# A change to a kernel

A Trainium2 kernel in Tile. Each change is traced through the code before it is run; then its result is given, and at the end why.

## The inputs

From the reference program:

~~~python
D_MODEL = 1024
BATCH = 1
SEQ = 1024
DEPTH = 1
ATT_HEADS = 4
ATT_QK_DIM = 64
ATT_V_DIM = 2 * ATT_QK_DIM
ATT_WIDTH = ATT_HEADS * ATT_V_DIM
Q_BLOCK = 128
NEG_LOGIT = -1e30
REL_BUCKETS = 32
REL_MAX_DIST = 128
LRU_WIDTH = 512
LRU_BLOCKS = 8
LRU_BLOCK_W = LRU_WIDTH // LRU_BLOCKS
LRU_CONV = 4
LRU_C = 8.0
SC_WIDTH = 512
SC_CONV = 3
CF_WIDTH = 512
CF_CONV = 31
N_BRANCH = 4
BRANCH_WIDTH = 512
FFN_HIDDEN = -(-8 * D_MODEL // (3 * 256)) * 256
PLE_DIM = 256
EPS = 1e-6
IN_WIDTHS = (ATT_WIDTH, ATT_WIDTH, ATT_WIDTH,
             LRU_WIDTH, LRU_WIDTH,
             SC_WIDTH, SC_WIDTH, SC_WIDTH,
             CF_WIDTH, CF_WIDTH,
             N_BRANCH * D_MODEL)
IN_TOTAL = sum(IN_WIDTHS)
kernel_name = "hybrid_parallel_gated_mixers"
_first_inputs = setup_inputs
_narrow_inputs = setup_inputs
~~~

The reference program's inputs, by name, type and shape:

~~~text
x: float32 [1, 1024, 1024]
p: float32 [1, 1, 1024, 256]
rel_bias: float32 [32, 4]
g_pre_mix: float32 [1, 1024]
w_in: float32 [1, 1024, 9216]
att_lambda: float32 [1, 4, 64]
att_subnorm_g: float32 [1, 128]
lru_conv_w: float32 [1, 4, 512]
lru_conv_b: float32 [1, 512]
lru_wa: float32 [1, 8, 64, 64]
lru_ba: float32 [1, 8, 64]
lru_wx: float32 [1, 8, 64, 64]
lru_bx: float32 [1, 8, 64]
lru_lambda: float32 [1, 512]
sc_conv_w: float32 [1, 3, 512]
cf_conv_w: float32 [1, 31, 512]
cf_conv_b: float32 [1, 512]
cf_ln_g: float32 [1, 512]
cf_ln_b: float32 [1, 512]
gate_b: float32 [1, 4, 1024]
w_branch: float32 [1, 4, 512, 1024]
w_o: float32 [1, 1024, 1024]
g_post_mix: float32 [1, 1024]
g_pre_ffn: float32 [1, 1024]
w_ffn_in: float32 [1, 1024, 5632]
w_ffn_out: float32 [1, 2816, 1024]
g_post_ffn: float32 [1, 1024]
w_ple_in: float32 [1, 256, 1024]
g_ple: float32 [1, 1024]
w_ple_gate: float32 [1, 1024, 1024]
~~~

## The kernel

This version passes the check below. Parts that the changes do not touch are left out, as marked.

~~~python
import math
from contextlib import ExitStack
import numpy as np
import concourse.bass as bass
import concourse.tile as tile
from concourse import mybir
from concourse.masks import make_identity
from concourse._compat import with_exitstack
F32 = mybir.dt.float32
F32R = mybir.dt.float32r
AF = mybir.ActivationFunctionType
ALU = mybir.AluOpType
AX = mybir.AxisListType.X
P = 128
S = 1024
D = 1024
NK = D // P
NT = S // P
HF = 512
HEADS = 4
BW = 512
NB = BW // P
HID = 2816
CF_K = 31
LAG = 2
NF = HID // P
EPS = 1e-6
LAM_INIT = 0.8 - 0.6 * math.exp(0.0)
C_Q, C_K, C_V, C_LX, C_LG, C_SB, C_SC, C_SX, C_CA, C_CG, C_GATE = [512 * i for i in range(11)]
MASKED = -8e30
U_BUFS, T_BUFS, T2_BUFS, RAW_BUFS, W_BUFS = 38, 6, 8, 2, 2
@with_exitstack
def tile_hybrid_layer(ctx: ExitStack, tc: tile.TileContext, a):
    nc = tc.nc
    x = a["x"][0]
    w_in = a["w_in"][0]
    w_br = a["w_branch"][0]
    cpool = ctx.enter_context(tc.tile_pool(name="cpool", bufs=1))
    up = ctx.enter_context(tc.tile_pool(name="up", bufs=U_BUFS))
    tp = ctx.enter_context(tc.tile_pool(name="tp", bufs=T_BUFS))
    t2 = ctx.enter_context(tc.tile_pool(name="t2", bufs=T2_BUFS))
    wp = ctx.enter_context(tc.tile_pool(name="wp", bufs=W_BUFS))
    gp = ctx.enter_context(tc.tile_pool(name="gp", bufs=2))
    sp = ctx.enter_context(tc.tile_pool(name="sp", bufs=4))
    dram = ctx.enter_context(tc.tile_pool(name="dram", bufs=1, space=bass.MemoryType.DRAM))
    serial = [0]
    def nm(s):
        serial[0] += 1
        return f"{s}_{serial[0]}"
    def utile(shape, dt, s):
        return up.tile(shape, dt, tag="u", name=nm(s))
    def ttile(n, s):
        return tp.tile([P, n], F32, tag="t", name=nm(s))
    def t2tile(s, dt=F32, shape=None):
        return t2.tile(shape or [P, HF], dt, tag="t2", name=nm(s))
    def stile(n, s):
        return sp.tile([P, n], F32, tag=f"s{n}", name=nm(s))
    def split(dst_hi, dst_lo, src):
        nc.scalar.activation(dst_hi, src, AF.Copy)
        nc.vector.tensor_sub(dst_lo, src, dst_hi.bitcast(F32))
    ident = cpool.tile([P, P], F32, name="ident")
    make_identity(nc, ident)
    eps_t = cpool.tile([P, 1], F32, name="eps_t")
    nc.vector.memset(eps_t, EPS)
    warm = cpool.tile([P, 1], F32, name="warm")
    nc.scalar.activation(warm, eps_t, AF.Sqrt)
    def bcast(ap, n, s):
        g = utile([P, n], F32, s)
        nc.scalar.dma_start(g, ap.broadcast_to([P, n]))
        return g
    def rms_scale(ss, n):
        r = stile(1, "rms")
        nc.scalar.activation(r, ss, AF.Sqrt, scale=1.0 / n, bias=eps_t)
        o = stile(1, "rstd")
        nc.vector.reciprocal(o, r)
        return o
    def sumsq(src, junk):
        ss = stile(1, "ss")
        nc.scalar.activation(junk, src, AF.Square, accum_out=ss)
        return ss
    class HalfT:
        def __init__(self, s):
            self.hi = [[utile([P, 2, HF], F32R, s + "h") for _ in range(4)] for _ in range(2)]
            self.lo = [[utile([P, 2, HF], F32R, s + "l") for _ in range(4)] for _ in range(2)]
        def part(self, tab, k, c0, n):
            h = c0 // HF
            return tab[h][k // 2][:, k % 2, c0 - h * HF:c0 - h * HF + n]
        def his(self, k, c0, n):
            return self.part(self.hi, k, c0, n)
        def los(self, k, c0, n):
            return self.part(self.lo, k, c0, n)
    def transpose_in(pool, tag, src, dst, t):
        h, c0 = t // 4, (t % 4) * P
        for b in range(2):
            ps = pool.tile([P, HF], F32, tag=tag, name=nm("tr"))
            for j in range(4):
                k = 4 * b + j
                nc.tensor.transpose(ps[:, j * P:(j + 1) * P], src[:, k * P:(k + 1) * P], ident)
            v = ps.rearrange("p (g j c) -> p g j c", g=2, j=2)
            for g in range(2):
                hi = dst.hi[h][2 * b + g][:, :, c0:c0 + P]
                lo = dst.lo[h][2 * b + g][:, :, c0:c0 + P]
                split(hi, lo, v[:, g])
    def load_w(src, nk=NK):
        raw = wp.tile([P, NK, P], F32, tag="raw", name=nm("raw"), bufs=RAW_BUFS)
        nc.sync.dma_start(raw[:, :nk, :], src.rearrange("(k p) c -> p k c", p=P))
        hi = wp.tile([P, NK, P], F32R, tag="whi", name=nm("whi"))
        lo = wp.tile([P, NK, P], F32R, tag="wlo", name=nm("wlo"))
        split(hi[:, :nk, :], lo[:, :nk, :], raw[:, :nk, :])
        return hi, lo
    def load_row(src, shape):
        raw = wp.tile(shape, F32, tag="raw", name=nm("raw"), bufs=RAW_BUFS)
        nc.sync.dma_start(raw, src)
        hi = utile(shape, F32R, "rwh")
        lo = utile(shape, F32R, "rwl")
        split(hi, lo, raw)
        return hi, lo
    def mm3(ps, triples, start=True, stop=True):
        n = len(triples)
        for i, (lh, ll, rh, rl) in enumerate(triples):
            nc.tensor.matmul(ps, lhsT=lh, rhs=rh, start=start and i == 0, stop=False)
            nc.tensor.matmul(ps, lhsT=lh, rhs=rl, start=False, stop=False)
            nc.tensor.matmul(ps, lhsT=ll, rhs=rh, start=False, stop=stop and i == n - 1)
    def run(steps):
        for f in steps:
            f()
    psA = ExitStack()
    pmm = psA.enter_context(tc.tile_pool(name="pmmA", bufs=2, space=bass.MemoryType.PSUM))
    pta = psA.enter_context(tc.tile_pool(name="ptaA", bufs=2, space=bass.MemoryType.PSUM))
    psc = psA.enter_context(tc.tile_pool(name="pscA", bufs=2, space=bass.MemoryType.PSUM))
    ed = dram.tile([S, D], F32, name="ed")
    def embed():
        steps = []
        def group(ts, cs):
            pe = pmm.tile([P, HF], F32, tag="mm", name=nm("pe"))
            mm3(pe, [(pT[k][0][:, ts], pT[k][1][:, ts], wpi[k][0][:, cs], wpi[k][1][:, cs]) for k in range(2)])
            e = t2tile("e")
            nc.scalar.activation(e, pe, AF.Copy)
            nc.scalar.dma_start(ed[ts, cs], e)
        wpi = [load_row(a["w_ple_in"][0][k * P:(k + 1) * P, :], [P, D]) for k in range(2)]
        pT = [(utile([P, S], F32R, "pTh"), utile([P, S], F32R, "pTl")) for _ in range(2)]
        for t in range(0, NT, 2):
            pt = t2tile("pt").rearrange("p (u c) -> p u c", u=2)
            nc.sync.dma_start(pt, a["p"][0, 0, t * P:(t + 2) * P, :].rearrange("(u p) c -> p u c", p=P))
            ps = psc.tile([P, HF], F32, tag="sc", name=nm("trp"))
            for k in range(2):
                for u in range(2):
                    nc.tensor.transpose(ps[:, (2 * k + u) * P:(2 * k + u + 1) * P], pt[:, u, k * P:(k + 1) * P], ident)
            for k in range(2):
                s = slice(t * P, (t + 2) * P)
                split(pT[k][0][:, s], pT[k][1][:, s], ps[:, 2 * k * P:(2 * k + 2) * P])
        for t in range(NT):
            ts = slice(t * P, (t + 1) * P)
            for c in range(2):
                cs = slice(c * HF, (c + 1) * HF)
                steps.append(lambda ts=ts, cs=cs: group(ts, cs))
        return steps
    v_hi, v_lo = {}, {}
    def load_v(b):
        c = C_V + b * 256
        return [load_row(w_in[q * 512:(q + 1) * 512, c:c + 256].rearrange("(k p) c -> p k c", p=P), [P, 4, 256])
                for q in range(2)]
    def proj_v(b, t, wv):
        if t % 4 == 0:
            v_hi[b, t // 4] = utile([P, 4, 256], F32R, "vh")
            v_lo[b, t // 4] = utile([P, 4, 256], F32R, "vl")
        ps = pmm.tile([P, HF], F32, tag="mm", name=nm("pv"))
        mm3(ps[:, 0:256], [(hT.his(k, t * P, P), hT.los(k, t * P, P), wv[k // 4][0][:, k % 4, :],
                            wv[k // 4][1][:, k % 4, :]) for k in range(NK)])
        split(v_hi[b, t // 4][:, t % 4, :], v_lo[b, t // 4][:, t % 4, :], ps[:, 0:256])
    def proj(col, evac):
        w = []
        ps = {}
        def step(h, part):
            if not w:
                w.extend(load_w(w_in[:, col:col + P]))
            hi, lo = w
            if part == 0:
                ps[h] = pmm.tile([P, HF], F32, tag="mm", name=nm("pz"))
            ks = range(part * 4, part * 4 + 4)
            mm3(ps[h], [(hi[:, k, :], lo[:, k, :], hT.his(k, h * HF, HF), hT.los(k, h * HF, HF)) for k in ks],
                part == 0, part == 1)
            if part == 1:
                evac(h, ps[h])
        return [lambda h=h, part=part: step(h, part) for h in range(2) for part in range(2)]
    def proj_qk(h):
        qs, kh, kl = [None] * 2, [None] * 2, [None]
        own = (slice(0, 64), slice(64, P))
        def evac_q(half, ps):
            s = slice(half * HF, (half + 1) * HF)
            for m in range(2):
                if half == 0:
                    qs[m] = utile([P, S], F32R, "qs")
                r, o = own[m], own[1 - m]
                nc.scalar.activation(qs[m][r, s], ps[r], AF.Copy)
                nc.vector.tensor_sub(qs[m][o, s], ps[r], qs[m][r, s].bitcast(F32))
        def evac_k(half, ps):
            s = slice(half * HF, (half + 1) * HF)
            for m in range(2):
                if half == 0:
                    kh[m] = utile([P, S], F32R, "kh")
                    if m == 1:
                        kl[0] = utile([P, S], F32R, "kl")
            for m in range(2):
                r, o = own[m], own[1 - m]
                nc.scalar.activation(kh[m][r, s], ps[r], AF.Copy)
                nc.scalar.activation(kh[m][o, s], ps[r], AF.Copy)
                nc.vector.tensor_sub(kl[0][r, s], ps[r], kh[m][r, s].bitcast(F32))
        return (qs, kh, kl), proj(C_Q + h * P, evac_q) + proj(C_K + h * P, evac_k)
    def attention(h, qk, fill):
        q_st, k_hi, k_lo = qk
        oall = utile([P, NT, P], F32, "oall")
        s1a = stile(8, "s1a")
        ssa = stile(8, "ssa")
        fill = list(fill)
        n_fill, n_done = len(fill), 0
        def scores(i):
            W = (i + 1) * P
            near = min(W, 256)
            qs = slice(i * P, (i + 1) * P)
            def score(ps, m, c0, c1):
                r = slice(m * 64, (m + 1) * 64)
                nc.tensor.matmul(ps, lhsT=q_st[m][:, qs], rhs=k_hi[m][:, c0:c1], start=True, stop=False)
                nc.tensor.matmul(ps, lhsT=q_st[m][r, qs], rhs=k_lo[0][r, c0:c1], start=False, stop=True)
            b8 = bias8[:, h, 256 - near:256]
            ss = stile(1, "sums")
            pm = []
            def soft(row, mx, m):
                p = ttile(S, "prob")
                nc.scalar.activation(p[:, :W], row, AF.Exp, bias=mx, scale=0.125,
                                     accum_out=s1a[:, i:i + 1] if m == 0 else ss)
                pm.append(p)
            if W <= HF:
                sc = psc.tile([P, 2, HF], F32, tag="sc", name=nm("sc"))
                for m in range(2):
                    score(sc[:, m, :W], m, 0, W)
                nv = sc[:, :, W - near:W]
                nc.vector.tensor_add(nv, nv, b8[:, None, :].broadcast_to([P, 2, near]))
                mx = stile(2, "mx")
                nc.vector.tensor_reduce(mx, sc[:, :, :W], axis=AX, op=ALU.max)
                nc.vector.tensor_scalar(mx, mx, -0.125, None, op0=ALU.mult)
                for m in range(2):
                    soft(sc[:, m, :W], mx[:, m:m + 1], m)
            else:
                for m in range(2):
                    sc = psc.tile([P, 2, HF], F32, tag="sc", name=nm("sc"))
                    score(sc[:, 0, S - W:HF], m, 0, W - HF)
                    score(sc[:, 1, :], m, W - HF, W)
                    row = sc.rearrange("p b c -> p (b c)")[:, S - W:S]
                    nc.vector.tensor_add(row[:, W - near:W], row[:, W - near:W], b8)
                    mx = stile(1, "mx")
                    nc.vector.tensor_reduce(mx, row, axis=AX, op=ALU.max)
                    nc.vector.tensor_scalar(mx, mx, -0.125, None, op0=ALU.mult)
                    soft(row, mx, m)
            rs = stile(1, "rs")
            nc.vector.reciprocal(rs, ss)
            ratio = stile(1, "ratio")
            nc.vector.tensor_scalar(ratio, rs, s1a[:, i:i + 1], neglam, op0=ALU.mult, op1=ALU.mult)
            nc.vector.scalar_tensor_tensor(pm[0][:, :W], in0=pm[1][:, :W], scalar=ratio, in1=pm[0][:, :W],
                                           op0=ALU.mult, op1=ALU.add)
            return pm[0]
        def turn(i, p):
            out = []
            for g0 in range(0, i + 1, 4):
                n = min(4, i + 1 - g0)
                ps = pta.tile([P, HF], F32, tag="ta", name=nm("ptr"))
                for j in range(n):
                    nc.tensor.transpose(ps[:, j * P:(j + 1) * P], p[:, (g0 + j) * P:(g0 + j + 1) * P], ident)
                th = t2tile("pth", F32R)
                tl = t2tile("ptl", F32R)
                split(th[:, :n * P], tl[:, :n * P], ps[:, :n * P])
                out += [(th[:, j * P:(j + 1) * P], tl[:, j * P:(j + 1) * P]) for j in range(n)]
            return out
        def weigh(i, pt):
            av = pta.tile([P, HF], F32, tag="ta", name=nm("av"))
            for kb, (ph, pl) in enumerate(pt):
                hc = slice((h % 2) * P, (h % 2 + 1) * P)
                vh = v_hi[h // 2, kb // 4][:, kb % 4, hc]
                vl = v_lo[h // 2, kb // 4][:, kb % 4, hc]
                nc.tensor.matmul(av[:, 0:P], lhsT=ph, rhs=vh, start=kb == 0, stop=False)
                nc.tensor.matmul(av[:, 0:P], lhsT=ph, rhs=vl, start=False, stop=False)
                nc.tensor.matmul(av[:, 0:P], lhsT=pl, rhs=vh, start=False, stop=kb == i)
            nc.vector.tensor_copy(oall[:, i, :], av[:, 0:P])
            junk = t2tile("junk")
            nc.scalar.activation(junk[:, 0:P], oall[:, i, :], AF.Square, accum_out=ssa[:, i:i + 1])
        prob = {0: scores(0)}
        for i in range(NT):
            if i + 1 < NT:
                prob[i + 1] = scores(i + 1)
            pt = turn(i, prob.pop(i))
            while n_done < n_fill * (i + 1) // NT:
                fill[n_done]()
                n_done += 1
            weigh(i, pt)
        r1 = stile(8, "r1")
        nc.vector.reciprocal(r1, s1a)
        f = stile(8, "f")
        nc.vector.tensor_mul(f, ssa, r1)
        nc.vector.tensor_mul(f, f, r1)
        nc.scalar.activation(f, f, AF.Sqrt, scale=1.0 / P, bias=eps_t)
        f2 = stile(8, "f2")
        nc.vector.reciprocal(f2, f)
        nc.vector.tensor_mul(f2, f2, r1)
        nc.vector.tensor_mul(oall, oall, f2[:, :, None].broadcast_to([P, NT, P]))
        y = utile([P, S], F32, "ya")
        for b in range(2):
            ps = pta.tile([P, HF], F32, tag="ta", name=nm("otr"))
            for j in range(4):
                nc.tensor.transpose(ps[:, j * P:(j + 1) * P], oall[:, 4 * b + j, :], ident)
            nc.scalar.activation(y[:, b * HF:(b + 1) * HF], ps, AF.Copy, scale=sub_g)
        return y
    merged = [None] * NK
    mT = []
    def gates(b, y, first=False, last=False, between=None):
        if last:
            mT.append(HalfT("mT"))
        for d in range(NK):
            gh, gl = load_w(w_in[:, C_GATE + b * D + d * P:C_GATE + b * D + (d + 1) * P])
            bh, bl = load_w(w_br[b][:, d * P:(d + 1) * P], NB)
            if first:
                merged[d] = utile([P, S], F32, "mrg")
            for h in range(2):
                s = slice(h * HF, (h + 1) * HF)
                pg = pmm.tile([P, HF], F32, tag="mm", name=nm("pg"))
                mm3(pg, [(gh[:, k, :], gl[:, k, :], hT.his(k, h * HF, HF), hT.los(k, h * HF, HF)) for k in range(NK)])
                g = gp.tile([P, HF], F32, tag="g", name=nm("gate"))
                nc.scalar.activation(g, pg, AF.Sigmoid, bias=gvec[:, b * NK + d:b * NK + d + 1])
                pb = pmm.tile([P, HF], F32, tag="mm", name=nm("pb"))
                mm3(pb, [(bh[:, k, :], bl[:, k, :], y[k][0][:, s], y[k][1][:, s]) for k in range(NB)])
                if first:
                    nc.vector.tensor_mul(merged[d][:, s], pb, g)
# ... lines 332 to 336 left out
                if between is not None:
                    between(2 * d + h)
    def conv(c, src, name, bias, j, K, t0, n, ops=None):
        def tap(k):
            sh = K - 1 - k
            a0 = max(t0, sh)
            if a0 >= t0 + n:
                return
            o = c[:, a0 - t0:n]
            nc.vector.scalar_tensor_tensor(o, in0=src[:, a0 - sh:t0 + n - sh], scalar=cv(name, j, k), in1=o,
                                           op0=ALU.mult, op1=ALU.add)
        def first():
            if bias is None:
                nc.vector.tensor_scalar(c, src[:, t0:t0 + n], cv(name, j, K - 1), None, op0=ALU.mult)
            else:
                nc.vector.tensor_scalar(c, src[:, t0:t0 + n], cv(name, j, K - 1), cv(bias, j),
                                        op0=ALU.mult, op1=ALU.add)
        return [first] + [lambda k=k: tap(k) for k in range(K - 1)]
    cf_u = []
    def cf_proj():
        def tile_steps(j):
            sg = []
            def evac_g(h, ps):
                if h == 0:
                    cf_u.append(utile([P, S], F32, "cfu"))
                g = t2tile("cfg")
                nc.scalar.activation(g, ps, AF.Sigmoid)
                sg.append(g)
            def evac_a(h, ps):
                nc.vector.tensor_mul(cf_u[j][:, h * HF:(h + 1) * HF], ps, sg[h])
            return proj(C_CG + j * P, evac_g) + proj(C_CA + j * P, evac_a)
        return sum([tile_steps(j) for j in range(NB)], [])
    def cf_conv():
        outs, steps = [], []
        for j in range(NB):
            c = utile([P, S], F32, "cfc")
            steps += conv(c, cf_u[j], "cf_conv_w", "cf_conv_b", j, CF_K, 0, S)
            outs.append(c)
        return outs, steps
    def cf_norm(c):
        y, rstd = [], []
        for h in range(2):
            s = slice(h * HF, (h + 1) * HF)
            mu = pta.tile([P, HF], F32, tag="ta", name=nm("mu"))
            for j in range(NB):
                nc.tensor.matmul(mu, lhsT=ones, rhs=c[j][:, s], start=j == 0, stop=j == NB - 1)
            var = pta.tile([P, HF], F32, tag="tr", name=nm("var"))
            for j in range(NB):
                nc.vector.tensor_sub(c[j][:, s], c[j][:, s], mu)
                sq = t2tile("sq")
                nc.scalar.activation(sq, c[j][:, s], AF.Square)
                nc.tensor.matmul(var, lhsT=ones, rhs=sq, start=j == 0, stop=j == NB - 1)
            sd = t2tile("sd")
            nc.scalar.activation(sd, var, AF.Sqrt, bias=eps_t)
            r = t2tile("rstd")
# ... lines 392 to 401 left out
    def lru():
# ... lines 403 to 409 left out
        for j in range(NB):
            zx = ttile(S, "lzx")
            def evac_x(h, ps):
                nc.scalar.activation(zx[:, h * HF:(h + 1) * HF], ps, AF.Copy)
            run(proj(C_LX + j * P, evac_x))
            gl = []
            def evac_g(h, ps):
                g = t2tile("lgelu")
                nc.scalar.activation(g, ps, AF.Gelu_apprx_tanh)
                gl.append(g)
# ... lines 420 to 422 left out
            for h in range(2):
# ... lines 424 to 426 left out
                pr = pta.tile([P, HF], F32, tag="ta", name=nm("pr"))
                nc.tensor.matmul(pr, lhsT=bds[:, 0, j, :], rhs=xc, start=True, stop=True)
                pi = pta.tile([P, HF], F32, tag="tr", name=nm("pi"))
# ... lines 430 to 447 left out
    def sconv(ys):
        def tile_steps(j):
            cx = ttile(S, "scx")
            y = utile([P, S], F32, "sy")
            ys.append(y)
            cs = []
            def evac_c(h, ps):
                c = t2tile("scc")
                nc.scalar.activation(c, ps, AF.Copy)
                cs.append(c)
            def evac_x(h, ps):
                nc.vector.tensor_mul(cx[:, h * HF:(h + 1) * HF], ps, cs[h])
            def evac_b(h, ps):
                c = t2tile("scv")
                run(conv(c, cx, "sc_conv_w", None, j, 3, h * HF, HF))
                nc.vector.tensor_mul(y[:, h * HF:(h + 1) * HF], ps, c)
            return proj(C_SC + j * P, evac_c) + proj(C_SX + j * P, evac_x) + proj(C_SB + j * P, evac_b)
        return [lambda j=j: tile_steps(j) for j in range(NB)]
    def split_all(ys):
        out = []
        for y in ys:
            hi, lo = utile([P, S], F32R, "ysh"), utile([P, S], F32R, "ysl")
            for h in range(2):
                s = slice(h * HF, (h + 1) * HF)
                split(hi[:, s], lo[:, s], y[:, s])
            out.append((hi, lo))
        return out
    def load_x(t):
        xt = utile([P, D], F32, "xt")
        nc.sync.dma_start(xt, x[t * P:(t + 1) * P, :])
        return xt
    tab = cpool.tile([P, 8], F32, name="tab")
    nc.scalar.dma_start(tab[0:32, 0:4], a["rel_bias"])
    nc.scalar.dma_start(tab[0:32, 4:8], a["rel_bias"][31:32, :].broadcast_to([32, 4]))
    hot = t2tile("hot")
    nc.scalar.dma_start(hot[0:32, 0:384], a["bucket_hot"])
    xts = [load_x(0)]
    g_bc = bcast(a["g_pre_mix"], D, "g_pre_mix")
    xts += [load_x(t) for t in range(1, 4)]
    hT = HalfT("hT")
    qk = {}
    qk[0], st = proj_qk(0)
    wv = None
    for t in range(NT):
        xt = xts[t]
        xn = ttile(D, "xn")
        r = rms_scale(sumsq(xt, xn), D)
        nc.vector.scalar_tensor_tensor(xn, in0=xt, scalar=r, in1=g_bc, op0=ALU.mult, op1=ALU.mult)
        transpose_in(pta, "ta", xn, hT, t)
        if t == 1:
            wv = load_v(0)
            xts += [load_x(u) for u in range(4, NT)]
        if t >= 1:
            proj_v(0, t - 1, wv)
        if t == 5:
            run(st[0:2] + st[4:6])
    proj_v(0, NT - 1, wv)
    run(st[2:4] + st[6:8])
    embed_steps = embed()
    tdf = stile(4, "tdf")
    nc.vector.tensor_sub(tdf[0:32], tab[0:32, 0:4], tab[0:32, 4:8])
    nc.vector.tensor_scalar(tdf[0:32], tdf[0:32], 8.0, None, op0=ALU.mult)
    trep = t2tile("trep").rearrange("p (h c) -> p h c", c=P)
    nc.vector.tensor_copy(trep[0:32], tdf[0:32, :, None].broadcast_to([32, HEADS, P]))
    bscr = dram.tile([P, HEADS, 384], F32, name="bscr")
    for g in range(2):
        rv = ttile(768, "rv").rearrange("p (h c) -> p h c", c=384)
        nc.vector.memset(rv[:, :, 256:384], MASKED)
        ps = psc.tile([P, 2, HF], F32, tag="sc", name=nm("pb"))
        for u in range(2):
            nc.tensor.matmul(ps[:, u, 0:384], lhsT=trep[0:32, 2 * g + u, :], rhs=hot[0:32, 0:384], start=True, stop=True)
        nc.vector.tensor_copy(rv[:, :, 0:256], ps[:, :, 0:256])
        nc.scalar.dma_start(bscr[:, 2 * g:2 * g + 2, :], rv)
    bias8 = utile([P, HEADS, 256], F32, "bias8")
    skew = bass.AP(tensor=bscr.tensor, offset=bscr.offset + 127, ap=[[HEADS * 384 - 1, P], [384, HEADS], [1, 256]])
    nc.scalar.dma_start(bias8, skew)
    vecs = [("lru_conv_w", 4), ("lru_conv_b", 1), ("lru_ba", 1), ("lru_bx", 1), ("lru_lambda", 1),
            ("sc_conv_w", 3), ("cf_conv_w", 31), ("cf_conv_b", 1), ("cf_ln_g", 1), ("cf_ln_b", 1)]
    rows = t2tile("rows")
    nc.vector.memset(rows, 0.0)
    pos, r0 = {}, 0
    for name, n in vecs:
        src = a[name]
        if name in ("lru_ba", "lru_bx"):
            src = src.rearrange("o b w -> o (b w)")
        elif n > 1:
            src = src[0]
        nc.scalar.dma_start(rows[r0:r0 + n, :], src)
        pos[name] = r0
        r0 += n
    NV = r0
    rows2 = t2tile("rows2")
    nc.vector.memset(rows2[:, :P], 0.0)
    nc.scalar.dma_start(rows2[0:32, 0:P], a["gate_b"][0].rearrange("b (d c) -> (b d) c", c=P))
    nc.scalar.dma_start(rows2[32:33, 0:P], a["att_subnorm_g"])
    cvec = cpool.tile([P, 4, NV], F32, name="cvec")
    ps = psc.tile([P, HF], F32, tag="sc", name=nm("tr"))
    for j in range(4):
        nc.tensor.transpose(ps[:, j * P:(j + 1) * P], rows[:, j * P:(j + 1) * P], ident)
    nc.vector.tensor_copy(cvec, ps.rearrange("p (j c) -> p j c", c=P)[:, :, 0:NV])
    gvec = cpool.tile([P, 33], F32, name="gvec")
    ps = psc.tile([P, HF], F32, tag="sc", name=nm("tr"))
    nc.tensor.transpose(ps[:, 0:P], rows2[:, 0:P], ident)
    nc.vector.tensor_copy(gvec, ps[:, 0:33])
    sub_g = cpool.tile([P, 1], F32, name="sub_g")
    nc.vector.tensor_scalar(sub_g, gvec[:, 32:33], 1.0 - LAM_INIT, None, op0=ALU.mult)
    def cv(name, j, k=0):
        return cvec[:, j, pos[name] + k:pos[name] + k + 1]
    lv = t2tile("lv")
    nc.scalar.dma_start(lv[:, 0:256], a["att_lambda"].rearrange("o f d -> o (f d)").broadcast_to([P, 256]))
    lq = t2tile("lq")
    lv4 = lv[:, 0:256].rearrange("p (f d) -> p f d", d=64)
    lq2 = lq[:, 0:128].rearrange("p (f d) -> p f d", d=64)
    nc.vector.tensor_mul(lq2, lv4[:, 0::2, :], lv4[:, 1::2, :])
    lsum = stile(2, "lsum")
    nc.vector.tensor_reduce(lsum, lq2, axis=AX, op=ALU.add)
    lexp = stile(2, "lexp")
    nc.scalar.activation(lexp, lsum, AF.Exp)
    neglam = cpool.tile([P, 1], F32, name="neglam")
    nc.vector.tensor_scalar(neglam, lexp[:, 1:2], lexp[:, 0:1], LAM_INIT, op0=ALU.subtract, op1=ALU.subtract)
    lam4 = cvec[:, :, pos["lru_lambda"]]
    z = stile(4, "z")
    nc.vector.tensor_scalar(z, lam4, -1.0, None, op0=ALU.mult)
    za = stile(4, "za")
    nc.vector.tensor_tensor(za, lam4, z, op=ALU.min)
    ez = stile(4, "ez")
    nc.scalar.activation(ez, za, AF.Exp)
    den = stile(4, "den")
    nc.vector.tensor_scalar(den, ez, 2.0, None, op0=ALU.add)
    q4 = stile(4, "q4")
    nc.vector.reciprocal(q4, den)
    at = cpool.tile([P, 4], F32, name="at")
    nc.vector.tensor_mul(at, ez, q4)
    at2 = cpool.tile([P, 4], F32, name="at2")
    nc.vector.tensor_mul(at2, at, at)
    ser = cpool.tile([P, 4], F32, name="ser")
    nc.vector.memset(ser, 1.0 / 19.0)
    for d in (17, 15, 13, 11, 9, 7, 5, 3, 1):
        nc.vector.tensor_mul(ser, ser, at2)
        nc.vector.tensor_scalar(ser, ser, 1.0 / d, None, op0=ALU.add)
    nc.vector.tensor_mul(ser, ser, at)
    zp = stile(4, "zp")
    nc.vector.tensor_scalar(zp, z, 0.0, 0.5, op0=ALU.max, op1=ALU.mult)
    nc.vector.tensor_add(ser, ser, zp)
    sp8 = cpool.tile([P, 4], F32, name="sp8")
    nc.vector.tensor_scalar(sp8, ser, 16.0, None, op0=ALU.mult)
    nsp8 = cpool.tile([P, 4], F32, name="nsp8")
    nc.vector.tensor_scalar(nsp8, ser, -16.0, None, op0=ALU.mult)
    ones = cpool.tile([P, P], F32, name="ones")
    nc.vector.memset(ones, 1.0 / BW)
    run(embed_steps)
    y_att = []
    qk[1], f = proj_qk(1)
    y_att.append(attention(0, qk[0], f))
    qk[2], f = proj_qk(2)
    y_att.append(attention(1, qk[1], f))
    qk[3], f = proj_qk(3)
    wv = load_v(1)
    run([lambda t=t: proj_v(1, t, wv) for t in range(NT)])
    y_att.append(attention(2, qk[2], f))
    y_att.append(attention(3, qk[3], cf_proj()))
    psA.close()
    psB = ExitStack()
    pmm = psB.enter_context(tc.tile_pool(name="pmmB", bufs=4, space=bass.MemoryType.PSUM))
    pta = psB.enter_context(tc.tile_pool(name="ptaB", bufs=2, space=bass.MemoryType.PSUM))
    cf, taps = cf_conv()
    def conv_some(n):
        run(taps[:n])
        del taps[:n]
    gates(0, split_all(y_att), first=True, between=lambda n: conv_some(5))
    y_sc = []
    steps = [st for f in sconv(y_sc)[:3] for st in f()]
    for st in steps:
        st()
        conv_some(2)
    conv_some(len(taps))
    y_cf = cf_norm(cf)
    run(sconv(y_sc)[3]())
    gates(3, y_cf)
    y_sc = split_all(y_sc)
# ... lines 628 to 633 left out
    x1d = dram.tile([S, D], F32, name="x1d")
    m = mT[0]
    h2T = HalfT("h2T")
    for t in range(NT):
        ts = slice(t * P, (t + 1) * P)
# ... lines 639 to 642 left out
        for c in range(2):
            cs = slice(c * HF, (c + 1) * HF)
            ps = pmm.tile([P, HF], F32, tag="mm", name=nm("po"))
            mm3(ps, [(m.his(k, t * P, P), m.los(k, t * P, P), wo[k][0][:, cs], wo[k][1][:, cs]) for k in range(NK)])
            junk = t2tile("junk")
# ... lines 648 to 654 left out
            o = t2tile("on")
# ... lines 656 to 666 left out
    def ffn_in(f):
# ... lines 668 to 671 left out
        for h in range(2):
            s = slice(h * HF, (h + 1) * HF)
            pg = pmm.tile([P, HF], F32, tag="mm", name=nm("fg"))
# ... lines 675 to 677 left out
            pu = pmm.tile([P, HF], F32, tag="mm", name=nm("fu"))
# ... lines 679 to 682 left out
    def ffn_out(ci, hid, wts):
        first, last = ci == 0, ci == len(chunks) - 1
        n = len(hid)
        for t in range(NT):
# ... lines 687 to 689 left out
            for c in range(2):
                cs = slice(c * HF, (c + 1) * HF)
                ps = pta.tile([P, HF], F32, tag="tr" if c == 1 and not last else "ta", name=nm("fo"))
# ... lines 693 to 705 left out
    def ffn_post(t):
        ts = slice(t * P, (t + 1) * P)
# ... lines 708 to 717 left out
        for b in range(2):
            ps = pta.tile([P, HF], F32, tag="tr", name=nm("tr3"))
# ... lines 720 to 726 left out
    def ple(t):
        ts = slice(t * P, (t + 1) * P)
# ... lines 729 to 731 left out
        for c in range(2):
            cs = slice(c * HF, (c + 1) * HF)
            pg = pmm.tile([P, HF], F32, tag="mm", name=nm("pgate"))
# ... lines 735 to 753 left out
_INS = ["x", "p", "rel_bias", "g_pre_mix", "w_in", "att_lambda", "att_subnorm_g", "lru_conv_w", "lru_conv_b",
# ... lines 755 to 757 left out
def bucket_hot():
    n = 255 - np.arange(384)
    nf = np.maximum(n, 1).astype(np.float32)
    large = 16 + (np.log(nf / np.float32(16)) / np.float32(math.log(8.0)) * np.float32(16)).astype(np.int32)
    b = np.where(n < 16, n, np.minimum(large, 31))
    return ((np.arange(32)[:, None] == b[None, :]) & (n >= 0)[None, :]).astype(np.float32)
def kernel(**inputs):
# ... lines 765 to 768 left out
    for name in _INS:
        arr = np.ascontiguousarray(inputs[name])
        arrays[f"in_{name}_dram"] = arr
        aps[name] = nc.dram_tensor(f"in_{name}_dram", arr.shape, mybir.dt.from_np(arr.dtype), kind="ExternalInput").ap()
    hot = bucket_hot()
    arrays["bucket_hot_dram"] = hot
    aps["bucket_hot"] = nc.dram_tensor("bucket_hot_dram", hot.shape, F32, kind="ExternalInput").ap()
    aps["out"] = nc.dram_tensor("out_0_dram", (1, S, D), F32, kind="ExternalOutput").ap()
# ... lines 777 to 781 left out
~~~

## The check

Each version is built for the chip and then run in the instruction-level simulator with its race detector on. The run must end, and the outputs must be finite and agree with the reference within bounds. A version can fail by a data race, a semaphore race, a deadlock, NaN or inf, wrong values, a read of memory that it has not written, or a refusal by the build. The simulator fills memory that was never written with NaN and refuses most reads of bytes that still belong to an earlier tile. Tile gives a tile its slot at its first write; tiles of one tag take their slots in the order in which the code first writes them, while other ready work may be reordered; a deadlock over slots is found when the kernel is built.

## Change 1, to the kernel above

~~~diff
--- before.py
+++ after.py
@@ -55,18 +55,18 @@
         return t2.tile(shape or [P, HF], dt, tag="t2", name=nm(s))
     def stile(n, s):
         return sp.tile([P, n], F32, tag=f"s{n}", name=nm(s))
-    def split(dst_hi, dst_lo, src):
+    def split(dst_hi, dst_lo, src, eng=None):
         nc.scalar.activation(dst_hi, src, AF.Copy)
-        nc.vector.tensor_sub(dst_lo, src, dst_hi.bitcast(F32))
+        (eng or nc.vector).tensor_sub(dst_lo, src, dst_hi.bitcast(F32))
     ident = cpool.tile([P, P], F32, name="ident")
     make_identity(nc, ident)
-    eps_t = cpool.tile([P, 1], F32, name="eps_t")
+    misc = cpool.tile([P, 16], F32, name="misc")
+    eps_t, warm, sub_g, neglam, sp8, nsp8 = [misc[:, i:j] for i, j in ((0, 1), (1, 2), (2, 3), (3, 4), (4, 8), (8, 12))]
     nc.vector.memset(eps_t, EPS)
-    warm = cpool.tile([P, 1], F32, name="warm")
     nc.scalar.activation(warm, eps_t, AF.Sqrt)
-    def bcast(ap, n, s):
+    def bcast(ap, n, s, eng=None):
         g = utile([P, n], F32, s)
-        nc.scalar.dma_start(g, ap.broadcast_to([P, n]))
+        (eng or nc.scalar).dma_start(g, ap.broadcast_to([P, n]))
         return g
     def rms_scale(ss, n):
         r = stile(1, "rms")
@@ -101,19 +101,26 @@
                 hi = dst.hi[h][2 * b + g][:, :, c0:c0 + P]
                 lo = dst.lo[h][2 * b + g][:, :, c0:c0 + P]
                 split(hi, lo, v[:, g])
-    def load_w(src, nk=NK):
+    def load_w(src, nk=NK, eng=None):
         raw = wp.tile([P, NK, P], F32, tag="raw", name=nm("raw"), bufs=RAW_BUFS)
         nc.sync.dma_start(raw[:, :nk, :], src.rearrange("(k p) c -> p k c", p=P))
         hi = wp.tile([P, NK, P], F32R, tag="whi", name=nm("whi"))
         lo = wp.tile([P, NK, P], F32R, tag="wlo", name=nm("wlo"))
-        split(hi[:, :nk, :], lo[:, :nk, :], raw[:, :nk, :])
+        split(hi[:, :nk, :], lo[:, :nk, :], raw[:, :nk, :], eng)
         return hi, lo
-    def load_row(src, shape):
+    def load_row_w(src, shape, eng=None):
+        raw = wp.tile(shape, F32, tag="raw", name=nm("raw"), bufs=RAW_BUFS)
+        nc.sync.dma_start(raw, src)
+        hi = wp.tile(shape, F32R, tag="whi", name=nm("whi"))
+        lo = wp.tile(shape, F32R, tag="wlo", name=nm("wlo"))
+        split(hi, lo, raw, eng)
+        return hi, lo
+    def load_row(src, shape, eng=None):
         raw = wp.tile(shape, F32, tag="raw", name=nm("raw"), bufs=RAW_BUFS)
         nc.sync.dma_start(raw, src)
         hi = utile(shape, F32R, "rwh")
         lo = utile(shape, F32R, "rwl")
-        split(hi, lo, raw)
+        split(hi, lo, raw, eng)
         return hi, lo
     def mm3(ps, triples, start=True, stop=True):
         n = len(triples)
@@ -130,35 +137,39 @@
     psc = psA.enter_context(tc.tile_pool(name="pscA", bufs=2, space=bass.MemoryType.PSUM))
     ed = dram.tile([S, D], F32, name="ed")
     def embed():
-        steps = []
-        def group(ts, cs):
+        w, pT = [], {}
+        def turn(h):
+            if not w:
+                w.extend(load_row_w(a["w_ple_in"][0][k * P:(k + 1) * P, :], [P, D], nc.gpsimd) for k in range(2))
+            hi, lo = utile([P, 2, HF], F32R, "pTh"), utile([P, 2, HF], F32R, "pTl")
+            for t in range(2):
+                pt = t2tile("pt").rearrange("p (u c) -> p u c", u=2)
+                r0 = h * HF + t * 256
+                nc.sync.dma_start(pt, a["p"][0, 0, r0:r0 + 256, :].rearrange("(u p) c -> p u c", p=P))
+                ps = pmm.tile([P, HF], F32, tag="mm", name=nm("trp"))
+                for k in range(2):
+                    for u in range(2):
+                        nc.tensor.transpose(ps[:, (2 * k + u) * P:(2 * k + u + 1) * P], pt[:, u, k * P:(k + 1) * P], ident)
+                split(hi[:, :, t * 256:(t + 1) * 256], lo[:, :, t * 256:(t + 1) * 256],
+                      ps.rearrange("p (k c) -> p k c", k=2))
+            pT[h] = hi, lo
+        def group(t, c):
+            hi, lo = pT[t // 4]
+            ts, cs = slice((t % 4) * P, (t % 4 + 1) * P), slice(c * HF, (c + 1) * HF)
             pe = pmm.tile([P, HF], F32, tag="mm", name=nm("pe"))
-            mm3(pe, [(pT[k][0][:, ts], pT[k][1][:, ts], wpi[k][0][:, cs], wpi[k][1][:, cs]) for k in range(2)])
+            mm3(pe, [(hi[:, k, ts], lo[:, k, ts], w[k][0][:, cs], w[k][1][:, cs]) for k in range(2)])
             e = t2tile("e")
             nc.scalar.activation(e, pe, AF.Copy)
-            nc.scalar.dma_start(ed[ts, cs], e)
-        wpi = [load_row(a["w_ple_in"][0][k * P:(k + 1) * P, :], [P, D]) for k in range(2)]
-        pT = [(utile([P, S], F32R, "pTh"), utile([P, S], F32R, "pTl")) for _ in range(2)]
-        for t in range(0, NT, 2):
-            pt = t2tile("pt").rearrange("p (u c) -> p u c", u=2)
-            nc.sync.dma_start(pt, a["p"][0, 0, t * P:(t + 2) * P, :].rearrange("(u p) c -> p u c", p=P))
-            ps = psc.tile([P, HF], F32, tag="sc", name=nm("trp"))
-            for k in range(2):
-                for u in range(2):
-                    nc.tensor.transpose(ps[:, (2 * k + u) * P:(2 * k + u + 1) * P], pt[:, u, k * P:(k + 1) * P], ident)
-            for k in range(2):
-                s = slice(t * P, (t + 2) * P)
-                split(pT[k][0][:, s], pT[k][1][:, s], ps[:, 2 * k * P:(2 * k + 2) * P])
-        for t in range(NT):
-            ts = slice(t * P, (t + 1) * P)
-            for c in range(2):
-                cs = slice(c * HF, (c + 1) * HF)
-                steps.append(lambda ts=ts, cs=cs: group(ts, cs))
+            nc.scalar.dma_start(ed[t * P:(t + 1) * P, cs], e)
+        steps = []
+        for h in range(2):
+            steps.append(lambda h=h: turn(h))
+            steps += [lambda t=t, c=c: group(t, c) for t in range(4 * h, 4 * h + 4) for c in range(2)]
         return steps
     v_hi, v_lo = {}, {}
-    def load_v(b):
+    def load_v(b, load, eng=None):
         c = C_V + b * 256
-        return [load_row(w_in[q * 512:(q + 1) * 512, c:c + 256].rearrange("(k p) c -> p k c", p=P), [P, 4, 256])
+        return [load(w_in[q * 512:(q + 1) * 512, c:c + 256].rearrange("(k p) c -> p k c", p=P), [P, 4, 256], eng)
                 for q in range(2)]
     def proj_v(b, t, wv):
         if t % 4 == 0:
@@ -168,12 +179,12 @@
         mm3(ps[:, 0:256], [(hT.his(k, t * P, P), hT.los(k, t * P, P), wv[k // 4][0][:, k % 4, :],
                             wv[k // 4][1][:, k % 4, :]) for k in range(NK)])
         split(v_hi[b, t // 4][:, t % 4, :], v_lo[b, t // 4][:, t % 4, :], ps[:, 0:256])
-    def proj(col, evac):
+    def proj(col, evac, eng=None):
         w = []
         ps = {}
         def step(h, part):
             if not w:
-                w.extend(load_w(w_in[:, col:col + P]))
+                w.extend(load_w(w_in[:, col:col + P], eng=eng))
             hi, lo = w
             if part == 0:
                 ps[h] = pmm.tile([P, HF], F32, tag="mm", name=nm("pz"))
@@ -183,7 +194,7 @@
             if part == 1:
                 evac(h, ps[h])
         return [lambda h=h, part=part: step(h, part) for h in range(2) for part in range(2)]
-    def proj_qk(h):
+    def proj_qk(h, eng=None):
         qs, kh, kl = [None] * 2, [None] * 2, [None]
         own = (slice(0, 64), slice(64, P))
         def evac_q(half, ps):
@@ -206,14 +217,12 @@
                 nc.scalar.activation(kh[m][r, s], ps[r], AF.Copy)
                 nc.scalar.activation(kh[m][o, s], ps[r], AF.Copy)
                 nc.vector.tensor_sub(kl[0][r, s], ps[r], kh[m][r, s].bitcast(F32))
-        return (qs, kh, kl), proj(C_Q + h * P, evac_q) + proj(C_K + h * P, evac_k)
-    def attention(h, qk, fill):
+        return (qs, kh, kl), proj(C_Q + h * P, evac_q, eng) + proj(C_K + h * P, evac_k, eng)
+    def head(h, qk):
         q_st, k_hi, k_lo = qk
-        oall = utile([P, NT, P], F32, "oall")
-        s1a = stile(8, "s1a")
-        ssa = stile(8, "ssa")
-        fill = list(fill)
-        n_fill, n_done = len(fill), 0
+        state = {}
+        s1a = cpool.tile([P, NT], F32, name=f"s1a_{h}")
+        ssa = cpool.tile([P, NT], F32, name=f"ssa_{h}")
         def scores(i):
             W = (i + 1) * P
             near = min(W, 256)
@@ -280,34 +289,52 @@
                 nc.tensor.matmul(av[:, 0:P], lhsT=ph, rhs=vh, start=kb == 0, stop=False)
                 nc.tensor.matmul(av[:, 0:P], lhsT=ph, rhs=vl, start=False, stop=False)
                 nc.tensor.matmul(av[:, 0:P], lhsT=pl, rhs=vh, start=False, stop=kb == i)
-            nc.vector.tensor_copy(oall[:, i, :], av[:, 0:P])
+            if i == 0:
+                state["o"] = utile([P, NT, P], F32, "oall")
+            oall = state["o"]
+            nc.scalar.activation(oall[:, i, :], av[:, 0:P], AF.Copy)
             junk = t2tile("junk")
-            nc.scalar.activation(junk[:, 0:P], oall[:, i, :], AF.Square, accum_out=ssa[:, i:i + 1])
+            nc.scalar.activation(junk[:, 0:P], av[:, 0:P], AF.Square, accum_out=ssa[:, i:i + 1])
+        def finish():
+            oall = state["o"]
+            r1 = stile(8, "r1")
+            nc.vector.reciprocal(r1, s1a)
+            f = stile(8, "f")
+            nc.vector.tensor_mul(f, ssa, r1)
+            nc.vector.tensor_mul(f, f, r1)
+            nc.scalar.activation(f, f, AF.Sqrt, scale=1.0 / P, bias=eps_t)
+            f2 = stile(8, "f2")
+            nc.vector.reciprocal(f2, f)
+            nc.vector.tensor_mul(f2, f2, r1)
+            nc.vector.tensor_mul(oall, oall, f2[:, :, None].broadcast_to([P, NT, P]))
+            y = utile([P, S], F32, "ya")
+            for b in range(2):
+                ps = pta.tile([P, HF], F32, tag="ta", name=nm("otr"))
+                for j in range(4):
+                    nc.tensor.transpose(ps[:, j * P:(j + 1) * P], oall[:, 4 * b + j, :], ident)
+                nc.scalar.activation(y[:, b * HF:(b + 1) * HF], ps, AF.Copy, scale=sub_g)
+            return y
+        return scores, turn, weigh, finish
+    def attention(qk, fills):
+        heads, y, ended = {}, [], 0
+        def scores(n):
+            h, i = divmod(n, NT)
+            if i == 0:
+                heads[h] = head(h, qk[h])
+            return heads[h][0](i)
         prob = {0: scores(0)}
-        for i in range(NT):
-            if i + 1 < NT:
-                prob[i + 1] = scores(i + 1)
-            pt = turn(i, prob.pop(i))
-            while n_done < n_fill * (i + 1) // NT:
-                fill[n_done]()
-                n_done += 1
-            weigh(i, pt)
-        r1 = stile(8, "r1")
-        nc.vector.reciprocal(r1, s1a)
-        f = stile(8, "f")
-        nc.vector.tensor_mul(f, ssa, r1)
-        nc.vector.tensor_mul(f, f, r1)
-        nc.scalar.activation(f, f, AF.Sqrt, scale=1.0 / P, bias=eps_t)
-        f2 = stile(8, "f2")
-        nc.vector.reciprocal(f2, f)
-        nc.vector.tensor_mul(f2, f2, r1)
-        nc.vector.tensor_mul(oall, oall, f2[:, :, None].broadcast_to([P, NT, P]))
-        y = utile([P, S], F32, "ya")
-        for b in range(2):
-            ps = pta.tile([P, HF], F32, tag="ta", name=nm("otr"))
-            for j in range(4):
-                nc.tensor.transpose(ps[:, j * P:(j + 1) * P], oall[:, 4 * b + j, :], ident)
-            nc.scalar.activation(y[:, b * HF:(b + 1) * HF], ps, AF.Copy, scale=sub_g)
+        for n in range(HEADS * NT):
+            h, i = divmod(n, NT)
+            done, todo = fills[h]
+            if n + 1 < HEADS * NT:
+                prob[n + 1] = scores(n + 1)
+            pt = heads[h][1](i, prob.pop(n))
+            if i < done:
+                run(todo[len(todo) * i // done:len(todo) * (i + 1) // done])
+            heads[h][2](i, pt)
+            if i == 1 and h > 0:
+                y.append(heads[h - 1][3]())
+        y.append(heads[HEADS - 1][3]())
         return y
     merged = [None] * NK
     mT = []
@@ -364,7 +391,7 @@
                 sg.append(g)
             def evac_a(h, ps):
                 nc.vector.tensor_mul(cf_u[j][:, h * HF:(h + 1) * HF], ps, sg[h])
-            return proj(C_CG + j * P, evac_g) + proj(C_CA + j * P, evac_a)
+            return proj(C_CG + j * P, evac_g, nc.gpsimd) + proj(C_CA + j * P, evac_a, nc.gpsimd)
         return sum([tile_steps(j) for j in range(NB)], [])
     def cf_conv():
         outs, steps = [], []
@@ -476,13 +503,13 @@
         xt = utile([P, D], F32, "xt")
         nc.sync.dma_start(xt, x[t * P:(t + 1) * P, :])
         return xt
+    xts = [load_x(0)]
+    g_bc = bcast(a["g_pre_mix"], D, "g_pre_mix", nc.sync)
     tab = cpool.tile([P, 8], F32, name="tab")
     nc.scalar.dma_start(tab[0:32, 0:4], a["rel_bias"])
     nc.scalar.dma_start(tab[0:32, 4:8], a["rel_bias"][31:32, :].broadcast_to([32, 4]))
     hot = t2tile("hot")
     nc.scalar.dma_start(hot[0:32, 0:384], a["bucket_hot"])
-    xts = [load_x(0)]
-    g_bc = bcast(a["g_pre_mix"], D, "g_pre_mix")
     xts += [load_x(t) for t in range(1, 4)]
     hT = HalfT("hT")
     qk = {}
@@ -495,7 +522,7 @@
         nc.vector.scalar_tensor_tensor(xn, in0=xt, scalar=r, in1=g_bc, op0=ALU.mult, op1=ALU.mult)
         transpose_in(pta, "ta", xn, hT, t)
         if t == 1:
-            wv = load_v(0)
+            wv = load_v(0, load_row)
             xts += [load_x(u) for u in range(4, NT)]
         if t >= 1:
             proj_v(0, t - 1, wv)
@@ -503,7 +530,6 @@
             run(st[0:2] + st[4:6])
     proj_v(0, NT - 1, wv)
     run(st[2:4] + st[6:8])
-    embed_steps = embed()
     tdf = stile(4, "tdf")
     nc.vector.tensor_sub(tdf[0:32], tab[0:32, 0:4], tab[0:32, 4:8])
     nc.vector.tensor_scalar(tdf[0:32], tdf[0:32], 8.0, None, op0=ALU.mult)
@@ -549,7 +575,6 @@
     ps = psc.tile([P, HF], F32, tag="sc", name=nm("tr"))
     nc.tensor.transpose(ps[:, 0:P], rows2[:, 0:P], ident)
     nc.vector.tensor_copy(gvec, ps[:, 0:33])
-    sub_g = cpool.tile([P, 1], F32, name="sub_g")
     nc.vector.tensor_scalar(sub_g, gvec[:, 32:33], 1.0 - LAM_INIT, None, op0=ALU.mult)
     def cv(name, j, k=0):
         return cvec[:, j, pos[name] + k:pos[name] + k + 1]
@@ -563,7 +588,6 @@
     nc.vector.tensor_reduce(lsum, lq2, axis=AX, op=ALU.add)
     lexp = stile(2, "lexp")
     nc.scalar.activation(lexp, lsum, AF.Exp)
-    neglam = cpool.tile([P, 1], F32, name="neglam")
     nc.vector.tensor_scalar(neglam, lexp[:, 1:2], lexp[:, 0:1], LAM_INIT, op0=ALU.subtract, op1=ALU.subtract)
     lam4 = cvec[:, :, pos["lru_lambda"]]
     z = stile(4, "z")
@@ -589,23 +613,25 @@
     zp = stile(4, "zp")
     nc.vector.tensor_scalar(zp, z, 0.0, 0.5, op0=ALU.max, op1=ALU.mult)
     nc.vector.tensor_add(ser, ser, zp)
-    sp8 = cpool.tile([P, 4], F32, name="sp8")
     nc.vector.tensor_scalar(sp8, ser, 16.0, None, op0=ALU.mult)
-    nsp8 = cpool.tile([P, 4], F32, name="nsp8")
     nc.vector.tensor_scalar(nsp8, ser, -16.0, None, op0=ALU.mult)
     ones = cpool.tile([P, P], F32, name="ones")
     nc.vector.memset(ones, 1.0 / BW)
-    run(embed_steps)
-    y_att = []
-    qk[1], f = proj_qk(1)
-    y_att.append(attention(0, qk[0], f))
-    qk[2], f = proj_qk(2)
-    y_att.append(attention(1, qk[1], f))
-    qk[3], f = proj_qk(3)
-    wv = load_v(1)
-    run([lambda t=t: proj_v(1, t, wv) for t in range(NT)])
-    y_att.append(attention(2, qk[2], f))
-    y_att.append(attention(3, qk[3], cf_proj()))
+    fills = []
+    for h in range(1, HEADS):
+        qk[h], f = proj_qk(h, nc.gpsimd)
+        fills.append([7, f])
+    cfp = cf_proj()
+    fills.append([8, cfp[8:]])
+    wv1 = []
+    def step_v(t):
+        if t == 0:
+            wv1.extend(load_v(1, load_row_w, nc.gpsimd))
+        proj_v(1, t, wv1)
+    fills[0][1] += embed()
+    fills[1][1] += [lambda t=t: step_v(t) for t in range(NT)]
+    fills[2][1] += cfp[:8]
+    y_att = attention(qk, fills)
     psA.close()
     psB = ExitStack()
     pmm = psB.enter_context(tc.tile_pool(name="pmmB", bufs=4, space=bass.MemoryType.PSUM))
~~~

### Trace

1. Hunks in order.
- `split` takes `eng`: the `tensor_sub` may run on GpSimd. Six constants become column slices of one cpool tile `misc` [128,16]. `bcast` takes an engine.
- `load_w` and `load_row` pass `eng`. New `load_row_w` puts hi/lo in wp tags "whi"/"wlo" (W_BUFS = 2 slots each).
- `embed` becomes 18 lazy steps. Its weights are in whi/wlo, pT is [128,2,512] tag "u", and the transposes move from psc "sc" to pmm "mm".
- `load_v` takes a loader; `proj` and `proj_qk` pass `eng`.
- `attention` splits into `head` (s1a, ssa in cpool) and one 32-trip loop. The `oall` copy moves to ScalarE, Square reads `av`, and `finish` of head h-1 runs at i == 1.
- `cf_proj` splits on GpSimd.
- `g_bc` loads on sync; the first `load_v` uses `load_row`; three cpool tiles go.
- `fills` are built: [7, qk1+embed], [7, qk2+step_v], [7, qk3+cfp[:8]], [8, cfp[8:]].

2. Are the GpSimd operands legal? Each call with `nc.gpsimd` has src `raw`, in1 `dst_hi.bitcast(F32)` and out `lo`, all in SBUF. The splits from PSUM (`ps.rearrange("p (k c) -> p k c", k=2)`, `proj_v`) pass no `eng` and stay on VectorE. The Trainium skill, "PSUM — Partial Sum Buffer", bars GpSimd from PSUM, and no such operand arises. All three operands cover partitions 0-127, so each Q7 core reads only its own partitions. The neighbouring GpSimd instructions are other splits on other tiles. Whether a float32r output is accepted on GpSimd, the Trainium skill does not say; this stays open as a possible refusal.

3. Is `misc` written before each read? `eps_t` col 0 is memset first. `sub_g` col 2 and `neglam` col 3 are written before `attention(qk, fills)`. `sp8` 4:8 and `nsp8` 8:12 are written in the setup. Cols 12:16 have no reader in the printed lines; lru's readers are partly left out. The `s1a`/`ssa` columns 0..7 are written by scores(0..7) and weigh(0..7) before `finish`.

4. Fill ranges, head 0: len 8+18 = 26, done 7. Bounds 26*i//7 = 0, 3, 7, 11, 14, 18, 22, 26.
- i=0: Q steps 0-2. i=1: Q step 3, K steps 4-6. i=2: K step 7, turn(0), group(0,0), group(0,1). i=6: last four groups.
- `scores(8)` for head 1 is traced at n=7, after K step 7, so `qk[1]` lists are filled.
Head 1: len 16, bounds 0, 2, 4, 6, 9, 11, 13, 16. step_v(0) is index 8 at i=3, step_v(7) at i=6. `v_hi[1, 0]` is first read in weigh at n=16, after that.
Head 2: index 8..15 are cfp[:8], tile j=0. Head 3: 24 steps, 3 per trip, j=1..3. `cf_u.append` happens in evac_g h=0 of tile j, in order of j, before `cf_u[j]` in evac_a.

5. Do whi/wlo deadlock with two slots? Order in head 0: Wq1 (steps 0-3), Wk1 (4-7), then two embed tiles at step 8. The first embed tile needs Wq1 released, last read at step 3. The second needs Wk1 released, last read at step 7. Both embed tiles live to step 25. The next load, Wq2, comes at n=8, later in the trace. Head 1: Wq2, Wk2, then `wv1` two tiles at index 8, read to index 15; Wq3 follows at n=16. Heads 2 and 3 load one weight per four steps. No tile waits on a reader traced after it. Sizes: [128,1024], [128,4,256] and [128,8,128] fp32 are all 4096 bytes per partition, so the tag does not grow.

6. pmm "mm", two slots. A `pz` tile lives from part 0 to part 1, at most across one trip; attention itself uses psc and pta. At i=2, ps[1] of K (opened step 6) closes at step 7 before `trp` at step 8. Each `trp` is released by its split, each `pe` by its Copy. PSUM banks are unchanged: mm 2, ta 2, sc 2×2, total 8. Four transposes into one bank overwrite disjoint columns, and the first `mm3` on each tile opens with `start`.

7. Embed indices. turn(0), t=0: rows 0:256, ps columns ordered (k, u), so view [p, k, 256] holds tokens r0..r0+255 and goes to `hi[:, :, 0:256]`. t=1 fills 256:512. turn(1) starts at r0 = 512. group(5,1): `pT[1]`, ts 128:256, rows 640:768 of `ed`, cs 512:1024. All 16 blocks of `ed` are written; its reader is in lines left out, later in the trace.

8. Tag "u", 38 slots, counted by hand. Standing: hT 16, v(0) 4, bias8 1 = 21.
- Head 0: qk0 5, oall0 1, qk1 5, pT 2 (pT[0] last read step 16, pT[1] at step 17) = 34, at most 36.
- Head 1: qk0 freed after scores(7), traced at n=6. qk1 5, oall0/ya0 1-2, oall1 1, qk2 5, v(1) 4 (i=3 and index 12 at i=5): 21+5+1+1+5+4 = 37. At i=1, oall0 and ya0 overlap, but qk2 then has only 2 and v(1) none: 21+5+2+1+2 = 31.
- n=15: qk1's last read, scores(15), was traced at n=14. Count falls to 32.
- Head 2: hT 16, bias8 1, v(1) 4, qk2 5, ya0, ya1, oall2, qk3 5, cfu0 = 35. v(0) was freed after weigh at n=15.
- Head 3: hT 16, bias8, v(1) 4, qk3 5, ya 3, oall3, cfu 4 = 34, ya3 after qk3 is gone.
Peak 37 of 38; no wait on a later release.

9. Tag "t2", 8 slots. At i≥4 `turn` holds 4 tiles until weigh. Fills between add `pt` or `e`, each released at once, or `cfg`, two held until evac_a. Head 2, i=5: index 11-12, sg 2 live, plus 4, plus junk = 7. Head 3, i=3 runs steps 9-11 (j=2 gate), i=4 runs 12-14: 4+2, then junk = 7. j=3 gate ends at step 19 (i=6), its evac_a at 21 and 23 (i=7), traced before weigh. Fits.

10. `weigh`: both readers of `av` are now ScalarE, so no two-engine access on that bank is added. `finish` at i == 1 takes two "ta" tiles after `av` is read. "s8" has r1, f, f2 in 4 slots. Tag "t": three prob tiles live of 6. Square on `av` gives the values Square on `oall` gave.

11. SBUF: cpool drops five small tiles net and gains eight [128,8] tiles of 32 bytes per partition; growth is small and left-out lines hide the total. Removed blocks carry no hand-written waits; Tile derives them.

12. Forecast. No certain fault appears: slot counts close (37 of 38, 7 of 8, 2 of 2), indices match, and each new name is written before use. The riskiest new access is the GpSimd `tensor_sub` into F32R `lo`; its memory legality is closed by `split(hi, lo, raw, eng)` with `raw` in SBUF, its dtype remains open. A refusal there ranks first among possible failures, a slot deadlock second. A pass is expected.

Verdict before the run: it passes the check (chance of passing: 66 in 100).

### Result

The version passed the check.

## Why change 1 passed

A near version deadlocked:

~~~text
DeadlockException: Deadlock detected!
Tile raw_146_859 (needed by I-860, InstDMACopy from kernel.py::106) is waiting for a slot of tag 'raw' of pool 'wp' (bufs=2); all of that tag's slots are held by raw_78_442, raw_84_479.
Tile whi_79_444 (needed by I-446, InstActivation from kernel.py::59) is waiting for a slot of tag 'whi' of pool 'wp' (bufs=2); all of that tag's slots are held by whi_36_181, whi_39_187.
If the tiles on a line above must be live at the same time, raise bufs= for their tag or give some of them another tag.
  line 803, in kernel: with tile.TileContext(nc) as tc:
~~~

From that version to this one:

~~~diff
--- before.py
+++ after.py
@@ -116,10 +116,10 @@
         split(hi, lo, raw, eng)
         return hi, lo
-    def load_row(src, shape):
+    def load_row(src, shape, eng=None):
         raw = wp.tile(shape, F32, tag="raw", name=nm("raw"), bufs=RAW_BUFS)
         nc.sync.dma_start(raw, src)
         hi = utile(shape, F32R, "rwh")
         lo = utile(shape, F32R, "rwl")
-        split(hi, lo, raw)
+        split(hi, lo, raw, eng)
         return hi, lo
     def mm3(ps, triples, start=True, stop=True):
@@ -168,7 +168,7 @@
         return steps
     v_hi, v_lo = {}, {}
-    def load_v(b, eng=None):
+    def load_v(b, load, eng=None):
         c = C_V + b * 256
-        return [load_row_w(w_in[q * 512:(q + 1) * 512, c:c + 256].rearrange("(k p) c -> p k c", p=P), [P, 4, 256], eng)
+        return [load(w_in[q * 512:(q + 1) * 512, c:c + 256].rearrange("(k p) c -> p k c", p=P), [P, 4, 256], eng)
                 for q in range(2)]
     def proj_v(b, t, wv):
@@ -523,5 +523,5 @@
         transpose_in(pta, "ta", xn, hT, t)
         if t == 1:
-            wv = load_v(0)
+            wv = load_v(0, load_row)
             xts += [load_x(u) for u in range(4, NT)]
         if t >= 1:
@@ -627,5 +627,5 @@
     def step_v(t):
         if t == 0:
-            wv1.extend(load_v(1, nc.gpsimd))
+            wv1.extend(load_v(1, load_row_w, nc.gpsimd))
         proj_v(1, t, wv1)
     fills[0][1] += embed()
~~~

The tightest place is the wp tags "whi"/"wlo", two slots each (`W_BUFS`). The change adds `load_row_w`, which puts long-lived weights there. In the prologue `wv` (two hi, two lo tiles) is loaded at `t == 1` and read until `proj_v(0, NT - 1, wv)`. Meanwhile `run(st[0:2] + st[4:6])` at `t == 5` loads the Q and K weights into both slots and holds them until `run(st[2:4] + st[6:8])`. Four "whi" tiles are live together if `wv` uses that tag.

The near version did that: its `load_v(0)` went through `load_row_w`. The message shows whi_79_444 (I-446) waiting while whi_36_181 and whi_39_187 hold both slots; counting the `nm` serials through the prologue, 36 and 39 are the two V tiles and 79 is the Q weight, so the holders are tiles, whose last readers are traced after the Q load. The "raw" wait of raw_146_859 follows: its holders, serials 78 and 84, are the Q and K loads at `t == 5`, whose splits wait for a "whi" slot. The rule, from the message: tiles live at once must fit the tag's bufs. Tile found this while building, so no program existed.

`wv = load_v(0, load_row)` keeps it right: `load_row` puts hi/lo in tag "u". The original kernel was protected the same way. The later `load_v(1, load_row_w, nc.gpsimd)` fits because indices 8 to 15 of `fills[1]` come after the K weight's last read and before the next load.

The trace in hindsight. Step 5 decided the attention part, but it skipped the prologue, where `load_v(0, load_row)` matters; step 1 only lists that line.
Step 8, "Peak 37 of 38": the step did not count the prologue, which peaks at 32 at t = 5 (xt 6..7 2, g_bc 1, hT 16, wv 4, v 4, qk0 5), so it is lower; the 37 stands for the attention loop.
Step 8, "at most 36": head 0 peaks at 34.
Step 11, "drops five small tiles net": six go, `misc` comes, five net, true.
Step 1, "three cpool tiles go", is false: those hunks remove four, `sub_g`, `neglam`, `sp8` and `nsp8`.
Step 9 counts one too many at head 2, i=5, and at head 3, i=4: the matmuls of `weigh`, the last readers of the four `turn` tiles, come before `junk` is written, so the count there is 6.
The result settles that the build accepts the GpSimd F32R `tensor_sub`; the chip is not run. Steps 3, 7 and 11 rested on left-out lines.

To carry over. When a loader is moved into a pool tag with few slots, list every call site, the prologue included, and count the tiles of that tag live between each first write and last read against bufs.
